# A change to a kernel

A Trainium2 kernel in Tile. Each change is traced through the code before it is run; then its result is given, and at the end why.

## The inputs

From the reference program:

~~~python
D_MODEL = 1024
BATCH = 1
SEQ = 512
DEPTH = 2
PLE_DIM = 256
EPS = 1e-6
MLA_HEADS = 4
MLA_Q_RANK = 384
MLA_KV_RANK = 256
MLA_NOPE = 128
MLA_ROPE = 64
MLA_V = 128
MLA_WIDTH = MLA_HEADS * MLA_V
ROPE_THETA = 10000.0
Q_BLOCK = 128
GLA_HEADS = 4
GLA_DK = 64
GLA_DV = 128
GLA_WIDTH = GLA_HEADS * GLA_DV
GLA_GATE_RANK = 16
GLA_TAU = 16.0
GLA_CHUNK = 64
D_MIX = MLA_WIDTH + GLA_WIDTH
IN_SPLITS = (
    MLA_Q_RANK,
    MLA_KV_RANK,
    MLA_ROPE,
    MLA_WIDTH,
    GLA_HEADS * GLA_DK,
    GLA_HEADS * GLA_DK,
    GLA_WIDTH,
    GLA_GATE_RANK,
    GLA_GATE_RANK,
    GLA_WIDTH,
)
D_IN = sum(IN_SPLITS)
HEAD_DIM = 64
N_ATTN_HEADS = 8
ATTN_WIDTH = N_ATTN_HEADS * HEAD_DIM
DILATED_PATTERNS = ((128, 1), (512, 4), (2048, 16))
NEG_INF = -1e30
N_DELTA_HEADS = 4
DELTA_DK = 128
DELTA_DV = 128
DELTA_K_WIDTH = N_DELTA_HEADS * DELTA_DK
DELTA_V_WIDTH = N_DELTA_HEADS * DELTA_DV
DELTA_CONV = 4
DELTA_CHUNK = 64
MIX_WIDTH = ATTN_WIDTH + DELTA_V_WIDTH
D_FF = 2816
def setup_inputs(seed=0):
    out = dict(first_inputs(seed))
    for name, value in second_inputs(seed + 1).items():
        if name != "x":
            out[name + "_2"] = value
    return out
def setup_inputs(seed=0):
    import zlib
    import numpy as np
    out = dict(_drawn_inputs(seed))
    spreads = {}
    factors = {'mla_q_norm': 8.0, 'mla_kv_norm': 8.0, 'ple_norm': 5.507, 'ffn_conv_b_2': 4.492}
    for name, (base, spread) in spreads.items():
        noise = np.random.default_rng([zlib.crc32(name.encode()), seed]).standard_normal(out[name].shape)
        drawn = base * np.exp(spread * noise) if base else spread * noise
        out[name] = __import__('jax').numpy.asarray(drawn.astype(out[name].dtype))
    for name, factor in factors.items():
        out[name] = (out[name] * factor).astype(out[name].dtype)
    return out
~~~

## The kernel

This version passes the check below. Parts that the changes do not touch are left out, as marked.

~~~python
from contextlib import ExitStack
import numpy as np
import concourse.bass as bass
import concourse.tile as tile
from concourse import mybir
F32 = mybir.dt.float32
F32R = mybir.dt.float32r
I32 = mybir.dt.int32
AF = mybir.ActivationFunctionType
ALU = mybir.AluOpType
AX = mybir.AxisListType
PSUM = bass.MemoryType.PSUM
DRAM = bass.MemoryType.DRAM
P = 128
SEQ = 512
NT = SEQ // P
D = 1024
KT = D // P
EPS = 1e-6
LAYERS = 2
# ... lines 21 to 23 left out
WR, WH, NRT = 2, 4, 4
# ... lines 25 to 32 left out
    same = (r[:, None] // 64) == (r[None, :] // 64)
    f = np.float32
    ident = np.eye(P, dtype=f)
# ... lines 36 to 46 left out
    eye16 = np.broadcast_to(np.eye(16, dtype=f), (P, 16, 16))
    ib, jb = i % 64, np.arange(64)[None, :]
    m16 = (ib // 32 == jb // 32) & (ib % 32 >= 16) & (jb % 32 < 16)
    m32 = (ib >= 32) & (jb < 32)
# ... lines 51 to 80 left out
def body(ctx, tc, a, out, plan, n1=LAYERS, n2=LAYERS, dbg=None):
# ... lines 82 to 84 left out
    def pool(name, stack, bufs=1, **kw):
        return stack.enter_context(tc.tile_pool(name=name, bufs=bufs, reuse_waits="tile", **kw))
# ... lines 87 to 91 left out
    sml = pool("sml", ctx, bufs=4)
    wk = pool("wk", ctx, bufs=2)
    dr = ctx.enter_context(tc.tile_pool(name="dr", bufs=2, space=DRAM))
    psum = ctx.enter_context(tc.tile_pool(name="psum", bufs=1, space=PSUM))
    banks, turn = {}, {}
    def deal(**roles):
        banks.clear()
        banks.update(roles)
    def bank(role):
        b = banks[role]
        i = turn[role] = (turn.get(role, -1) + 1) % len(b)
        return psum.tile([P, 512], F32, tag=f"b{b[i]}", name=f"ps_{role}")
    deal(mm=(0, 1, 2, 3), tr=(4, 5, 6, 7))
    ident = base.tile([P, P], F32, name="ident")
    powm = base.tile([P, 4], F32, name="powm")
    nc.gpsimd.memset(powm, -0.5)
    ones = base.tile([P, 4], F32, name="ones")
    nc.gpsimd.memset(ones, 1.0)
    off = [0]
    lead = [0]
    def take(n, pick):
# ... lines 113 to 115 left out
        with tc.high_priority(offset=lead[0]):
# ... lines 117 to 119 left out
            lo = wts.tile([P, 1024], F32R, tag="wl", name="wl", bufs=WH)
# ... lines 121 to 123 left out
    def take_n(name, l, cols, kts):
        c = len(cols)
        g = max(1, 1024 // c)
        res = []
        for i in range(0, len(kts), g):
            ks = kts[i:i + g]
            def pick(I, ks=ks):
                w = I[name][l][:, cols]
                return np.concatenate([w[k * P:(k + 1) * P] for k in ks], 1)
            hi, lo = take(c * len(ks), pick)
            for j in range(len(ks)):
                res.append((hi[:, j * c:(j + 1) * c], lo[:, j * c:(j + 1) * c]))
        return res
    def take_t(name, l, colsets, kt):
# ... lines 138 to 141 left out
        hi, lo = take(P * kt * len(colsets), pick)
        res = []
        for i in range(len(colsets)):
            res.append([(hi[:, (i * kt + k) * P:(i * kt + k + 1) * P],
                         lo[:, (i * kt + k) * P:(i * kt + k + 1) * P]) for k in range(kt)])
        return res
    def mm3(ps, l, r, start, stop):
        nc.tensor.matmul(ps, l[0], r[0], start=start, stop=False)
        nc.tensor.matmul(ps, l[0], r[1], start=False, stop=False)
        nc.tensor.matmul(ps, l[1], r[0], start=False, stop=stop)
    def cut(pair, sl):
        return pair[0][:, sl], pair[1][:, sl]
    def tsl(t, n=P):
        return slice(t * n, (t + 1) * n)
    def v4(ap):
        return ap.rearrange("p (t c) -> p t c", t=NT)
    def mid(ap, n):
        return ap.unsqueeze(1).to_broadcast([ap.shape[0], n, ap.shape[1]])
    def end(ap, n):
        return ap.unsqueeze(2).to_broadcast([P, ap.shape[1], n])
    late = []
    def flush():
# ... lines 164 to 169 stand in the diff
            pss = [bank("mm") for _ in range(NT)]
            for k in range(nk):
                for t in range(NT):
                    mm3(pss[t][:, :c], cut(xk[k], tsl(t)), w[k], k == 0, k == nk - 1)
            for t in range(NT):
                evac(t, pss[t])
            return
        for t in range(NT):
# ... lines 178 to 183 stand in the diff
            if t in then:
                then[t]()
    def t_out(w, xk, evac):
        nk = len(w)
# ... lines 188 to 193 stand in the diff
        pss = []
        banks["first"] = (0, 1, 2, 4)
        for t in range(NT):
            ps = bank("first")
            for k in range(KT):
                mm3(ps[:, :c], cut(xk[k], tsl(t)), w[k], k == 0, k == KT - 1)
            if late:
                late.pop(0)()
            if t in then:
                then[t]()
            pss.append(ps)
        return pss
    def t_out_halves(ws, xk):
        pss = [bank("mm") for _ in ws]
        for hf in range(2):
            sl = slice(hf * 256, hf * 256 + 256)
            for w, ps in zip(ws, pss):
                for k in range(len(w)):
                    mm3(ps[:, sl], w[k], cut(xk[k], sl), k == 0, k == len(w) - 1)
                flush()
        return pss
    def split(src, hi, lo):
        nc.scalar.copy(hi, src)
        nc.vector.tensor_tensor(lo, src, hi.bitcast(F32), ALU.subtract)
    def split_scaled(src, s, hi, lo):
        nc.scalar.activation(hi, src, AF.Copy, scale=s)
        nc.vector.scalar_tensor_tensor(lo, src, s, hi.bitcast(F32), ALU.mult, ALU.subtract)
    def flip(src, n=NT, role="tr", w=P):
        ps = bank(role)
        for j in range(n):
            nc.tensor.transpose(ps[:w, tsl(j)], src[:, tsl(j, w)], ident)
        return ps
    def rstd(ss, w, inv_n, pl=sml, bufs=4):
        r = pl.tile([P, 4], F32, tag="rstd", name="rstd", bufs=bufs)
        nc.gpsimd.tensor_scalar(r[:, :w], ss, inv_n, EPS, ALU.mult, ALU.add)
        r2 = sml.tile([P, 4], F32, tag="rstd2", name="rstd2")
        nc.gpsimd.tensor_tensor(r2[:, :w], r[:, :w], powm[:, :w], ALU.pow)
        return r2
    def sumsq(src, junk):
        ss = sml.tile([P, 1], F32, tag="ss", name="ss")
        nc.scalar.activation(junk, src, AF.Square, accum_out=ss)
        return ss
    H0, H1 = slice(0, 512), slice(512, 1024)
    def rstd2(halves, junk):
        ss = sml.tile([P, 2], F32, tag="ss2", name="ss2")
# ... lines 239 to 242 left out
        r2 = sml.tile([P, 1], F32, tag="r2o", name="r2o")
# ... lines 244 to 254 left out
    def act_tiles():
        xh = [acts.tile([P, 4, SEQ], F32R, tag="xh", name="xh", bufs=2) for _ in range(2)]
        xl = [acts.tile([P, 4, SEQ], F32R, tag="xl", name="xl", bufs=2) for _ in range(2)]
        return xh, xl
# ... lines 259 to 262 left out
    def klist(xt):
        xh, xl = xt
        return [(xh[k // 4][:, k % 4], xl[k // 4][:, k % 4]) for k in range(KT)]
    def norm_t(halves, gain, t, xt, pl=wk, bufs=2, r=None):
# ... lines 267 to 278 left out
    def tmp(n=512):
        return wk.tile([P, 512], F32, tag="th", name="th")[:, :n]
# ... lines 281 to 284 left out
        sv = src.rearrange("p h (s d) -> p h s d", s=2)
# ... lines 286 to 290 left out
        nc.scalar.activation(th, src, AF.Tanh, scale=0.5)
        nc.vector.scalar_tensor_tensor(dst, th, 1.0, src, ALU.add, ALU.mult)
    def heads(ap, h=4):
        return ap.rearrange("p (h d) -> p h d", h=h)
# ... lines 295 to 362 left out
    def layer1(l, xt, xd, CS, SN, cst, pss):
        scan, diag2, icst1, amask = cst
        lead[0] = 15
        xk = klist(xt)
# ... lines 367 to 374 left out
            def gt(tag, n):
                return pc.tile([P, SEQ], F32, tag=tag, name=tag, bufs=n)
# ... lines 377 to 468 left out
                S = pc.tile([P, 8, P], F32, tag="S", name="S", bufs=1)
# ... lines 470 to 483 left out
                    nc.tensor.matmul(o[:, tsl(t)], gs[h]["A"][:, t], gv[:, t, tsl(h)], start=t == 0, stop=False)
# ... lines 485 to 492 left out
                ss = sml.tile([P, 4], F32, tag="ss4", name="ss4")
# ... lines 494 to 627 left out
                    mx = sml.tile([P, 1], F32, tag="mx", name="mx")
                    nc.vector.tensor_reduce(mx, s, AX.X, ALU.max, negate=True)
                    e = pa.tile([P, 512], F32, tag="e", name="e", bufs=EB)
                    ls = sml.tile([P, 1], F32, tag="ls", name="ls")
# ... lines 632 to 646 left out
            def values(h, hf, pp):
                sl = slice(hf * 256, hf * 256 + 256)
                o = bank("o")[:, :256]
                for j in range(NT):
                    mm3(o, (vm[0][:, j, tsl(h)], vm[1][:, j, tsl(h)]), (pp[0][:, j], pp[1][:, j]), j == 0, j == NT - 1)
                y = pa.tile([P, 256], F32, tag="y", name="y", bufs=2)
                nc.vector.tensor_tensor(y, o, sga[:, h, sl], ALU.mult)
                split(y, yt[0][0][:, h, sl], yt[1][0][:, h, sl])
# ... lines 655 to 666 left out
        with ExitStack() as co:
# ... lines 668 to 673 left out
            for c in range(2):
                w = take_n("w_out", l, np.arange(c * 512, c * 512 + 512), range(KT))
                def ev(t, ps, c=c):
                    xs = x[:, t, c * 512:c * 512 + 512]
                    nc.vector.tensor_tensor(xs, ps, xs, ALU.add)
                    if c == 1:
                        with tc.high_priority(offset=0):
                            norm_t(two(x[:, t]), g, t, x2)
# ... lines 682 to 688 left out
            last = l == LAYERS - 1
# ... lines 690 to 693 left out
            for c in range(2):
                w = take_n("w_ple_gate", l, np.arange(c * 512, c * 512 + 512), range(KT))
                def ev(t, ps, c=c):
# ... lines 697 to 720 left out
    def block2(xt, xd, pss):
        with ExitStack() as c2:
# ... lines 723 to 727 left out
            for l in range(LAYERS):
                p_ = b2.tile([P, PAR2], F32, name=f"par2_{l}")
                nc.sync.dma_start(p_, a["par2"][l])
                par.append(p_)
                r_ = b2.tile([P, ROW2], F32, name=f"row2_{l}")
                nc.sync.dma_start(r_, a["row2"][l:l + 1, :].partition_broadcast(P))
                row.append(r_)
            dA = [dr.tile([P, 4, 256], F32, name=f"dA{l}", bufs=1) for l in range(LAYERS)]
            dT = [[dr.tile([P, 4, 256], F32, name=f"dT{l}{i}", bufs=1) for i in range(2)] for l in range(LAYERS)]
            zt = tmp()
            nc.gpsimd.memset(zt, 0.0)
            for l in range(n2):
                for d in dT[l]:
                    for g in range(2):
                        nc.sync.dma_start(d[:, 2 * g:2 * g + 2], zt.rearrange("p (h c) -> p h c", h=2))
            for l in range(n2):
                yk, mix0 = mix2(l, rt, xt, par[l], row[l], dA[l], dT[l], pss)
                xt, xd, pss = ffn2(l, rt, xd, par[l], yk, mix0)
        return xd
    def mix2(l, rt, xt, par, row, dA, dT, pss):
        lead[0] = 50
        xk = klist(xt)
# ... lines 750 to 756 stand in the diff
            def cc(n):
                return cst2[:, CST2[n][0]:CST2[n][0] + CST2[n][1]]
# ... lines 759 to 765 stand in the diff
                return ap.rearrange("p h t -> p (h t)")
            F, B = slice(0, 64), slice(64, 128)
            HF = (F, B)
            def b64(ap):
                return ap.rearrange("p (n c) -> p n c", c=64)
            d_gain, a_log, dt_b = row[:, 0:128], row[:, 128:132], row[:, 132:136]
            half_w = pm.tile([P, 48], F32, name="half_w")
            nc.vector.tensor_scalar(half_w, par[:, 0:48], 0.5, None, ALU.mult)
            banks["mm"] = (0, 1, 2, 4, 5, 6, 7)
            z = [rt() for _ in range(NT)]
            bb, aa = s16("bb"), s16("aa")
            for j in range(2):
                def ev(t, ps, j=j):
                    zs, th = z[t][:, tsl(j, 256)], tmp(256)
                    hs = slice(2 * j, 2 * j + 2)
                    silu2(ps[:, :256], th if j else zs, 256)
                    if j == 0:
                        nc.vector.scalar_tensor_tensor(heads(zs, 2), heads(zs, 2), 0.5, mid(d_gain, 2), ALU.mult, ALU.mult)
                        nc.vector.tensor_copy(bb[:, hs, t], ps[:, 256:258])
                        nc.vector.tensor_copy(aa[:, hs, t], ps[:, 258:260])
                        return
                    for i in range(2):
# ... lines 788 to 791 left out
                        nc.vector.tensor_copy(aa[o, hs, t], ps[i, 258:260])
                if j == 0:
                    for t in range(NT):
                        ev(t, pss[t])
                else:
                    n_out(z_w(l, j), xk, 260, ev)
            banks["mm"] = (0, 1, 2)
            beta, sp, e1, graw = s16("beta"), s16("sp"), s16("e1"), s16("graw")
            nc.scalar.activation(beta, bb, AF.Tanh, scale=0.5)
            nc.vector.tensor_scalar(beta, beta, 0.5, 0.5, ALU.mult, ALU.add)
            nc.vector.tensor_tensor(aa, aa, end(dt_b, NT), ALU.add)
            nc.scalar.activation(e1, aa, AF.Abs)
            nc.scalar.activation(e1, e1, AF.Exp, scale=-1.0)
            nc.scalar.activation(e1, e1, AF.Ln, bias=1.0)
            nc.vector.tensor_scalar(sp, aa, 0.0, None, ALU.max)
            nc.vector.tensor_tensor(sp, sp, e1, ALU.add)
            ea = pm.tile([P, 4], F32, name="ea")
            nc.scalar.activation(ea, a_log, AF.Exp)
            nc.vector.tensor_scalar(ea, ea, -1.0, None, ALU.mult)
            nc.vector.tensor_tensor(graw, sp, end(ea, NT), ALU.mult)
# ... lines 812 to 832 stand in the diff
            def chunks(ap):
                return ap.rearrange("p (t u c) -> p t u c", t=NT, u=2)
            def conv_silu_(m, ps, dst):
                acc = gt("cv", 5)
                nc.scalar.activation(acc, ps, AF.Copy, scale=half_w[:, 4 * m + 3:4 * m + 4])
                for j in range(1, 4):
                    nc.vector.scalar_tensor_tensor(acc[:, j:], ps[:, :SEQ - j], half_w[:, 4 * m + 3 - j:4 * m + 4 - j],
                                                   acc[:, j:], ALU.mult, ALU.add)
                th = tmp()
                nc.scalar.activation(th, acc, AF.Tanh)
                if m % 4 < 2:
                    nc.vector.scalar_tensor_tensor(dst, th, 1.0, acc, ALU.add, ALU.mult)
                else:
                    for u in range(2):
                        nc.vector.scalar_tensor_tensor(chunks(dst)[:, :, 1 - u], chunks(th)[:, :, u], 1.0,
                                                       chunks(acc)[:, :, u], ALU.add, ALU.mult)
            def dn(m, dst):
                w, = take_t("w_in_2", l, [o_[3] + np.arange(m * P, m * P + P)], KT)
                t_out(w, xk, lambda ps: conv_silu(m, ps, dst))
            low = {"A": 0, "qT": 0, "ET": 1, "kN": 1}
            def set4(tag, dt_=F32):
                if tag in low:
                    return op_tile(low[tag], tag, dt_)
                return pm.tile([P, 4, SEQ], dt_, tag=tag, name=tag, bufs=1)
            def rows(ap):
                return [ap[:, i] for i in range(4)]
# ... lines 859 to 866 stand in the diff
            def k_rows(h):
                nc.scalar.copy(kN[h], flip(kT[h]))
                sq = tmp()
                for t in range(NT):
                    nc.scalar.activation(sq[:, tsl(t)], kN[h][:, tsl(t)], AF.Square, accum_out=ssk[:, h, t:t + 1])
                rk = rstd(ssk[:, h], 4, 1.0)
# ... lines 873 to 883 stand in the diff
                    for p in HF:
# ... lines 885 to 930 stand in the diff
                        nc.tensor.matmul(ps[p, tsl(t, 64)], chunks(kT[h])[:, t, u], chunks(qT[h])[:, t, u],
                                         start=True, stop=True)
                for u, p in enumerate(HF):
                    nc.vector.tensor_tensor(chunks(ET_[p, h])[:, :, u], b64(ps[p]), b64(E[p, h // 2, tsl(h % 2, 256)]),
                                            ALU.mult)
# ... lines 936 to 1004 stand in the diff
                        for t in range(NT):
                            for p, b in zip(HF, ps):
# ... lines 1007 to 1013 stand in the diff
                        for j in range(2):
                            nc.scalar.activation(chunks(wT_[:, 2 * g + j])[:, :, u], b64(ps[:, tsl(j, 256)]), AF.Copy,
# ... lines 1016 to 1123 stand in the diff
                    mm3(ps, cut(klist(yt)[k], tsl(t)), wo[k], k == 0, k == KT - 1)
                nc.scalar.copy(mix0[t], ps)
            units = []
# ... lines 1127 to 1156 stand in the diff
            dbg(f"y2{l}", yt[0][0].bitcast(F32), [P, 4, SEQ])
            dbg(f"y2d{l}", yt[0][1].bitcast(F32), [P, 4, SEQ])
        return klist(yt), mix0
    PART = (14, 8)
    def ffn2(l, rt, xd, par, yk, mix0):
        with ExitStack() as cf:
            pf = pool(f"pf{l}", cf)
            deal(mm=(0, 1, 2, 3), tr=(4, 5, 6, 7))
            lead[0] = 80
# ... lines 1166 to 1171 left out
            def add_norm(t, m, g, src, dst):
                xs = pf.tile([P, D], F32, tag="xs", name="xs", bufs=2)
                nc.sync.dma_start(xs, src[:, t])
                r = rstd2(m, [tmp(), tmp()])
# ... lines 1176 to 1180 left out
            def ev(t, ps):
                m = [mix0[t], half()]
                nc.scalar.copy(m[1], ps)
                with tc.high_priority(offset=80):
                    add_norm(t, m, g1, xd, xm)
                    norm_t(m, g2, t, x2)
            n_out(take_n("w_out_2", l, np.arange(512, 1024), range(KT)), yk, 512, ev)
            xk = klist(x2)
            lead[0] = 5
            w0, b0 = 48, 48 + 132
            def conv(m, ps):
                acc = rt()
                nc.scalar.activation(acc, ps, AF.Identity, scale=par[:, w0 + 3 * m + 2:w0 + 3 * m + 3],
                                     bias=par[:, b0 + m:b0 + m + 1])
# ... lines 1195 to 1201 left out
            last = l == n2 - 1
            x3 = xo = pss = None
            for part, npair in enumerate(PART):
                hid = klist(act_tiles()) if part == 0 else []
                while len(hid) < npair:
                    hid.append((pf.tile([P, SEQ], F32R, tag="hh", name="hh", bufs=8),
# ... lines 1208 to 1230 left out
                for c in range(2):
                    w = take_n("ffn_w_out_2", l, np.arange(c * 512, c * 512 + 512), range(done, done + npair))
                    def ev(t, ps, c=c, part=part):
                        if part == 0:
                            nc.scalar.copy(fp[t][c], ps)
                            return
                        nc.vector.tensor_tensor(fp[t][c], fp[t][c], ps, ALU.add)
                        if c == 1:
                            with tc.high_priority(offset=40):
                                add_norm(t, fp[t], g3, xm, out if last else xo)
                                if not last:
                                    norm_t(fp[t], g4, t, x3)
# ... lines 1243 to 1296 left out
~~~

## The check

Each version is built for the chip and then run in the instruction-level simulator with its race detector on. The run must end, and the outputs must be finite and agree with the reference within bounds. A version can fail by a data race, a semaphore race, a deadlock, NaN or inf, wrong values, a read of memory that it has not written, or a refusal by the build. The simulator fills memory that was never written with NaN and refuses most reads of bytes that still belong to an earlier tile. Tile gives a tile its slot at its first write; tiles of one tag take their slots in the order in which the code first writes them, while other ready work may be reordered; a deadlock over slots is found when the kernel is built. The race detector takes semaphore waits and drains, with what follows from them, as order. Queue order serves between TensorE's matmuls and transposes, except in the row-tile case below; on another engine it does not order a compute instruction's write after an earlier compute instruction's read, whatever the distance. It also counts as data races, when nothing orders them, two engines on one PSUM bank and 32-partition quadrant, reads included; two matmuls from different row tiles of one tiling mode into one bank and quadrant; and two Pool instructions in which different Q7 cores both read or both write the same 16 partitions, the cores being counted from each operand's start partition. A wait on an engine's compute instruction covers its earlier compute instructions. Most reads of SBUF or PSUM bytes last written under another tensor's name are refused, padding included.

## Change 1, to the kernel above

~~~diff
--- before.py
+++ after.py
@@ -164,6 +164,21 @@
         with tc.high_priority(offset=0):
             while late:
                 late.pop(0)()
+    steps = []
+    def later(n, fn):
+        steps.append([n, fn])
+    def tick():
+        for s in steps:
+            s[0] -= 1
+        while True:
+            due = [s for s in steps if s[0] <= 0]
+            if not due:
+                return
+            steps.remove(due[0])
+            due[0][1]()
+    def settle():
+        while steps:
+            tick()
     def n_out(w, xk, c, evac, k_outer=False, then={}):
         nk = len(w)
         if k_outer:
@@ -178,6 +193,7 @@
             ps = bank("mm")
             for k in range(nk):
                 mm3(ps[:, :c], cut(xk[k], tsl(t)), w[k], k == 0, k == nk - 1)
+                tick()
             if late:
                 late.pop(0)()
             evac(t, ps)
@@ -188,6 +204,7 @@
         ps = bank("mm")
         for k in range(nk):
             mm3(ps, w[k], xk[k], k == 0, k == nk - 1)
+            tick()
         flush()
         evac(ps)
     def first(w, xk, c, then={}):
@@ -750,7 +767,8 @@
         rng, o_ = rng2, o2
         with ExitStack() as cm:
             pm = pool(f"pm{l}", cm)
-            deal(mm=(0, 1, 2), tr=(3,), d=(4, 5, 6, 7), pv=(4,), qv=(5,), dS=(6, 7), po=(5,),
+            cm.enter_context(tc.manual_schedule(engines={mybir.EngineType.PE}))
+            deal(mm=(0, 1, 2), tr=(3,), d=(4, 5, 6, 7), pv=(4,), qv=(5,), dS=(6, 7), po=(3,),
                  s=(0, 1, 4), pt=(2, 5), o=(3,), mo=(6, 7))
             cst2 = pm.tile([P, CONSTS["cst2"].shape[1]], F32, name="cst2")
             nc.sync.dma_start(cst2, a["cst2"])
@@ -759,7 +777,7 @@
             def gt(tag, n):
                 return pm.tile([P, SEQ], F32, tag=tag, name=tag, bufs=n)
             def dt():
-                return gt("dt", 6)
+                return gt("dt", 8)
             def s16(nm):
                 return pm.tile([P, 4, NT], F32, name=nm)
             def f16(ap):
@@ -812,21 +830,23 @@
             ngraw = s16("ngraw")
             nc.vector.tensor_scalar(ngraw, graw, -1.0, None, ALU.mult)
             decl = pm.tile([P, 4, NT, 2], F32, name="decl")
-            ps = bank("d")
-            nc.tensor.matmul(ps[:, 0:16], cc("tri"), f16(graw), start=True, stop=True)
-            nc.tensor.matmul(ps[:, 16:32], cc("same"), f16(graw), start=True, stop=True)
-            pd = ps[:, 32:64].rearrange("p (h t u) -> p h t u", h=4, u=2)
-            for u in range(2):
-                for g in range(2):
-                    hs = slice(2 * g, 2 * g + 2)
-                    nc.tensor.matmul(pd[:, hs, :, u ^ g], cc("same")[:, 64 * u:64 * u + 1].to_broadcast([P, P]),
-                                     graw[:, hs], start=True, stop=True)
             kd, eg = s16("kd"), s16("eg")
-            nc.vector.tensor_copy(f16(eg), ps[:, 0:16])
-            nc.vector.tensor_tensor(f16(kd), ps[:, 16:32], f16(eg), ALU.subtract)
-            nc.scalar.activation(kd, kd, AF.Exp)
-            nc.scalar.activation(eg, eg, AF.Exp)
-            nc.scalar.activation(decl, pd, AF.Exp)
+            def decays():
+                ps = bank("d")
+                nc.tensor.matmul(ps[:, 0:16], cc("tri"), f16(graw), start=True, stop=True)
+                nc.tensor.matmul(ps[:, 16:32], cc("same"), f16(graw), start=True, stop=True)
+                pd = ps[:, 32:64].rearrange("p (h t u) -> p h t u", h=4, u=2)
+                for u in range(2):
+                    for g in range(2):
+                        hs = slice(2 * g, 2 * g + 2)
+                        nc.tensor.matmul(pd[:, hs, :, u ^ g], cc("same")[:, 64 * u:64 * u + 1].to_broadcast([P, P]),
+                                         graw[:, hs], start=True, stop=True)
+                nc.vector.tensor_copy(f16(eg), ps[:, 0:16])
+                nc.vector.tensor_tensor(f16(kd), ps[:, 16:32], f16(eg), ALU.subtract)
+                nc.scalar.activation(kd, kd, AF.Exp)
+                nc.scalar.activation(eg, eg, AF.Exp)
+                nc.scalar.activation(decl, pd, AF.Exp)
+            later(6, decays)
             def conv_silu(m, ps, dst):
                 with tc.high_priority(offset=0):
                     conv_silu_(m, ps, dst)
@@ -859,8 +879,8 @@
             wT_, ET_, kN, qT = set4("A"), set4("ET"), rows(set4("kN")), rows(set4("qT"))
             nc.gpsimd.memset(ET_, 0.0)
             kT = rows(set4("kT"))
-            A = pm.tile([P, 2, SEQ], F32, name="A")
-            E = pm.tile([P, 2, SEQ], F32, name="E")
+            EA = set4("lo")
+            E, A = EA[:, 0:2], EA[:, 2:4]
             ssk, ssq = s16("ssk"), s16("ssq")
             sv, sa, sk = s16("sv"), s16("sa"), s16("sk")
             cq, cq2 = s16("cq"), s16("cq2")
@@ -873,11 +893,16 @@
                 nc.vector.tensor_tensor(sv[:, h], beta[:, h], rk[:, :4], ALU.mult)
                 nc.vector.tensor_tensor(sa[:, h], sv[:, h], rk[:, :4], ALU.mult)
                 nc.vector.tensor_tensor(sk[:, h], sa[:, h], eg[:, h], ALU.mult)
-            for h in range(4):
-                dn(4 + h, kT[h])
-                late.append(lambda h=h: k_rows(h))
+            def k_heads():
+                for h in range(4):
+                    dn(4 + h, kT[h])
+                    later(10, lambda h=h: k_rows(h))
+                    if h % 2:
+                        later(2 if h == 1 else 1, lambda g=h // 2: log_decays(g))
+                        later(11, lambda g=h // 2: k_scores(g))
             tri = cc("tri")
-            for g in range(2):
+            dk = [None, None]
+            def log_decays(g):
                 M = bank("d")
                 for i in range(8):
                     h, t, o = 2 * g + i // NT, i % NT, M[:, tsl(i, 64)]
@@ -885,46 +910,47 @@
                         nc.tensor.matmul(o[p], ngraw[:, h, t:t + 1].to_broadcast([P, 64]), tri[:, p], start=True, stop=False)
                     for p in HF:
                         nc.tensor.matmul(o[p], tri[:, p], graw[:, h, t:t + 1].to_broadcast([P, 64]), start=False, stop=True)
-                d = dt()
+                dk[g] = d = dt()
                 nc.vector.tensor_tensor(b64(d), b64(M), mid(cc("mask_ls"), 8), ALU.add)
                 nc.vector.scalar_tensor_tensor(b64(E[:, g]), b64(M), -1.0, mid(cc("mask_u"), 8), ALU.mult, ALU.add)
-                flush()
                 nc.scalar.activation(d, d, AF.Exp)
                 nc.scalar.activation(E[:, g], E[:, g], AF.Exp)
-                G = bank("d")
+            def k_scores(g):
+                G, d = bank("d"), dk[g]
                 for i in range(8):
                     for p in HF:
                         kc = chunks(kT[2 * g + i // NT])[:, i % NT, HF.index(p)]
                         nc.tensor.matmul(G[p, tsl(i, 64)], kc, kc, start=True, stop=True)
                 nc.vector.tensor_tensor(d, d, G, ALU.mult)
                 nc.vector.tensor_tensor(b64(A[:, g]), b64(d), end(f16(sa[:, 2 * g:2 * g + 2]), 64), ALU.mult)
-                nc.scalar.dma_start(dA[:, 2 * g:2 * g + 2], A[:, g].rearrange("p (h c) -> p h c", h=2))
+                nc.sync.dma_start(dA[:, 2 * g:2 * g + 2], A[:, g].rearrange("p (h c) -> p h c", h=2))
+                if g:
+                    invert()
             def diag(d, u):
                 row_ = 4 * 256
                 return bass.AP(d.tensor, d.offset + 16 * (u * row_ + u % 4), [[64, 16], [row_, 16], [1, 16]])
-            LR = dt().rearrange("p (b r c) -> p b r c", b=2, r=16)
-            Lb, Rb = LR[:, 0], LR[:, 1]
-            for u in range(8):
-                nc.scalar.dma_start(Lb[16 * u:16 * u + 16], diag(dA, u))
-            nc.sync.dma_start(Rb, a["eye16"])
-            tmpb = tmp(256).rearrange("p (r c) -> p r c", r=16)
-            for j in range(15):
-                n = 15 - j
-                tv = tmpb[:, :n, :j + 1]
-                nc.vector.tensor_tensor(tv, Lb[:, j + 1:, j:j + 1].to_broadcast([P, n, j + 1]),
-                                        Rb[:, j:j + 1, :j + 1].to_broadcast([P, n, j + 1]), ALU.mult)
-                nc.vector.tensor_tensor(Rb[:, j + 1:, :j + 1], Rb[:, j + 1:, :j + 1], tv, ALU.subtract)
-            nc.vector.tensor_copy(Lb, Rb.rearrange("p r c -> p c r"))
-            for u in range(8):
-                nc.scalar.dma_start(diag(dT[0], u), Rb[16 * u:16 * u + 16])
-                nc.scalar.dma_start(diag(dT[1], u), Lb[16 * u:16 * u + 16])
+            def invert():
+                LR = dt().rearrange("p (b r c) -> p b r c", b=2, r=16)
+                Lb, Rb = LR[:, 0], LR[:, 1]
+                for u in range(8):
+                    nc.sync.dma_start(Lb[16 * u:16 * u + 16], diag(dA, u))
+                nc.sync.dma_start(Rb, a["eye16"])
+                tmpb = tmp(256).rearrange("p (r c) -> p r c", r=16)
+                for j in range(15):
+                    n = 15 - j
+                    tv = tmpb[:, :n, :j + 1]
+                    nc.vector.tensor_tensor(tv, Lb[:, j + 1:, j:j + 1].to_broadcast([P, n, j + 1]),
+                                            Rb[:, j:j + 1, :j + 1].to_broadcast([P, n, j + 1]), ALU.mult)
+                    nc.vector.tensor_tensor(Rb[:, j + 1:, :j + 1], Rb[:, j + 1:, :j + 1], tv, ALU.subtract)
+                nc.vector.tensor_copy(Lb, Rb.rearrange("p r c -> p c r"))
+                for d, b in zip(dT, (Rb, Lb)):
+                    for u in range(8):
+                        nc.sync.dma_start(diag(d, u), b[16 * u:16 * u + 16])
+                merge_start()
             def q_rows(h):
-                sq = tmp()
-                nc.scalar.activation(sq, qT[h], AF.Square)
-                ps = bank("tr")
+                sq, ps = tmp(), flip(qT[h])
                 for t in range(NT):
-                    nc.tensor.matmul(ps[:, t:t + 1], sq[:, tsl(t)], ones[:, 0:1], start=True, stop=True)
-                nc.vector.tensor_copy(ssq[:, h], ps[:, 0:NT])
+                    nc.scalar.activation(sq[:, tsl(t)], ps[:, tsl(t)], AF.Square, accum_out=ssq[:, h, t:t + 1])
                 ps = bank("tr")[:, :256]
                 for t in range(NT):
                     for u, p in enumerate(HF):
@@ -936,69 +962,64 @@
                 rq = rstd(ssq[:, h], 4, 1.0)
                 nc.vector.tensor_scalar(cq[:, h], rq[:, :4], float(P ** -0.5), None, ALU.mult)
                 nc.vector.tensor_tensor(cq2[:, h], cq[:, h], cq[:, h], ALU.mult)
-            for h in range(4):
-                dn(h, qT[h])
-                late.append(lambda h=h: q_rows(h))
             vs = rows(set4("vs"))
-            for h in range(4):
-                vT = gt("cv", 5)
-                dn(8 + h, vT)
-                late.append(lambda h=h, vT=vT: nc.vector.tensor_tensor(v4(vs[h]), v4(flip(vT)), end(sv[:, h], P), ALU.mult))
-            lead[0] = 30
             aqT = pm.tile([P, 4, SEQ], F32, name="aqT")
             akT = pm.tile([P, 4, SEQ], F32, name="akT")
             av = pm.tile([P, NT, SEQ], F32, name="av")
             cs2 = gt("cs", 1)
             nc.sync.dma_start(cs2, a["rope"])
             cos, sin = v4(cs2[:, 0:256]), v4(cs2[:, 256:512])
-            for i, dst, s in ((0, aqT, 0.125), (1, akT, 1.0)):
-                def ev(t, ps, dst=dst, s=s):
+            w_v = []
+            def ev_a(dst, s):
+                def ev(t, ps):
                     r = gt("cv", 5)
                     rope(heads(ps, 8), cos[:, t], sin[:, t], heads(r, 8))
-                    nc.scalar.activation(dst[:, :, tsl(t)], v4(flip(r)), AF.Copy, scale=s)
-                n_out(take_n("w_in_2", l, rng(i), range(KT)), xk, 512, ev)
-            w_v = take_n("w_in_2", l, rng(2), range(KT))
+                    later(7, lambda: nc.scalar.activation(dst[:, :, tsl(t)], v4(flip(r)), AF.Copy, scale=s))
+                return ev
             def v_rows(t, role="mm"):
                 ps = bank(role)
                 for k in range(KT):
                     mm3(ps, cut(xk[k], tsl(t)), w_v[k], k == 0, k == KT - 1)
-                flush()
+                    tick()
                 nc.scalar.copy(av[:, t], ps)
-            for t in range(2):
-                v_rows(t)
-            yt = act_tiles()
             def halves(f):
                 ps = bank("d"), bank("d")
                 for i in range(8):
                     for p, b in zip(HF, ps):
                         f(i, p, b)
                 return tuple(zip(HF, ps))
-            def merges():
-                uN = pm.tile([P, NT, SEQ], F32, tag="kT", name="uN", bufs=1)
+            uN = []
+            def merge_start():
+                uN.append(pm.tile([P, NT, SEQ], F32, tag="kT", name="uN", bufs=1))
                 for g in range(2):
-                    T, TT = dt(), dt()
-                    for x, d in ((T, dT[0]), (TT, dT[1])):
-                        nc.scalar.dma_start(x.rearrange("p (h c) -> p h c", h=2), d[:, 2 * g:2 * g + 2])
-                    As = dt(), dt()
-                    for A_, m in zip(As, ("m16", "m32")):
-                        nc.gpsimd.tensor_tensor(b64(A_), b64(A[:, g]), mid(cc(m), 8), ALU.mult)
-                    for A_ in As:
-                        if A_ is As[1]:
-                            for j in range(2):
-                                ps = bank("d")
-                                for t in range(NT):
-                                    nc.tensor.transpose(ps[F, tsl(t)], TT[:, tsl(NT * j + t, 64)], ident)
-                                for u, p in enumerate(HF):
-                                    nc.scalar.copy(b64(T[p, tsl(j, 256)]), chunks(ps[F])[:, :, u])
-                        X = dt()
-                        for p, ps in halves(lambda i, p, b: nc.tensor.matmul(
-                                b[p, tsl(i, 64)], A_[p, tsl(i, 64)], TT[p, tsl(i, 64)], start=True, stop=True)):
-                            nc.scalar.copy(X[p], ps[p])
-                        for p, ps in halves(lambda i, p, b: nc.tensor.matmul(
-                                b[p, tsl(i, 64)], T[p, tsl(i, 64)], X[p, tsl(i, 64)], start=True, stop=True)):
-                            nc.vector.tensor_tensor(TT[p], TT[p], ps[p], ALU.subtract)
-                    Tk = dt()
+                    merge(g, 46 + 2 * g)
+            def merge(g, wait):
+                T, TT = dt(), dt()
+                for x, d in ((T, dT[0]), (TT, dT[1])):
+                    nc.sync.dma_start(x.rearrange("p (h c) -> p h c", h=2), d[:, 2 * g:2 * g + 2])
+                X, Tk = dt(), dt()
+                As = Tk, A[:, g]
+                for A_, m in zip(As, ("m16", "m32")):
+                    nc.gpsimd.tensor_tensor(b64(A_), b64(A[:, g]), mid(cc(m), 8), ALU.mult)
+                def left(A_):
+                    for p, ps in halves(lambda i, p, b: nc.tensor.matmul(
+                            b[p, tsl(i, 64)], A_[p, tsl(i, 64)], TT[p, tsl(i, 64)], start=True, stop=True)):
+                        nc.scalar.copy(X[p], ps[p])
+                def right():
+                    for p, ps in halves(lambda i, p, b: nc.tensor.matmul(
+                            b[p, tsl(i, 64)], T[p, tsl(i, 64)], X[p, tsl(i, 64)], start=True, stop=True)):
+                        nc.vector.tensor_tensor(TT[p], TT[p], ps[p], ALU.subtract)
+                def turn():
+                    for j in range(2):
+                        ps = bank("d")
+                        for t in range(NT):
+                            nc.tensor.transpose(ps[F, tsl(t)], TT[:, tsl(NT * j + t, 64)], ident)
+                        for u, p in enumerate(HF):
+                            nc.scalar.copy(b64(T[p, tsl(j, 256)]), chunks(ps[F])[:, :, u])
+                def last():
+                    right()
                     nc.vector.tensor_tensor(b64(Tk), b64(TT), end(f16(sk[:, 2 * g:2 * g + 2]), 64), ALU.mult)
+                def values_():
                     for j in range(2):
                         h = 2 * g + j
                         ps = bank("d"), bank("d")
@@ -1007,7 +1028,8 @@
                                 nc.tensor.matmul(b[p, tsl(t)], TT[p, tsl(NT * j + t, 64)], vs[h][p, tsl(t)],
                                                  start=True, stop=True)
                         for p, b in zip(HF, ps):
-                            nc.scalar.copy(uN[p, :, tsl(h)], v4(b[p]))
+                            nc.scalar.copy(uN[0][p, :, tsl(h)], v4(b[p]))
+                def keys():
                     for u, (p, ps) in enumerate(halves(lambda i, p, b: nc.tensor.matmul(
                             b[:, tsl(i, 64)], kN[2 * g + i // NT][p, tsl(i % NT)], Tk[p, tsl(i, 64)],
                             start=True, stop=True))):
@@ -1016,108 +1038,143 @@
                                                  scale=-1.0)
                     for h in (2 * g, 2 * g + 1):
                         nc.vector.tensor_tensor(v4(kN[h]), v4(kN[h]), end(kd[:, h], P), ALU.mult)
-                S = pm.tile([P, 4, P], F32, tag="S", name="S", bufs=3)
-                nc.gpsimd.memset(S, 0.0)
-                order = [(g, 2 * g + j) for j in range(2) for g in range(2)]
-                for t in range(NT):
-                    vn = gt("vn", 2)
-                    qv = bank("qv")
-                    for u in range(2):
-                        pv = bank("pv")
-                        for x, ps in ((wT_, pv), (None, qv)):
-                            for g, h in order:
-                                xh = qT[h] if x is None else x[:, h]
-                                nc.tensor.matmul(ps[HF[u ^ g], tsl(h)], chunks(xh)[:, t, u ^ g], S[:, h],
-                                                 start=True, stop=True)
-                            if x is not None:
-                                for g in range(2):
-                                    p, c = HF[u ^ g], tsl(g, 256)
-                                    nc.vector.tensor_tensor(vn[p, c], uN[p, t, c], pv[p, c], ALU.add)
-                        if 2 * t + u < 7:
-                            S_ = pm.tile([P, 4, P], F32, tag="S", name="S", bufs=3)
-                            nc.gpsimd.tensor_tensor(S_, S, end(decl[:, :, t, u], P), ALU.mult)
-                            dS = bank("dS"), bank("dS")
-                            for g, h in order:
-                                p = HF[u ^ g]
-                                nc.tensor.matmul(dS[g][:, tsl(h % 2)], kN[h][p, tsl(t)], vn[p, tsl(h)], start=True, stop=True)
-                            for g in range(2):
-                                Sg = S_[:, 2 * g:2 * g + 2]
-                                nc.vector.tensor_tensor(Sg, Sg, heads(dS[g][:, :256], 2), ALU.add)
-                            S = S_
-                    oN = uN[:, t]
-                    nc.vector.tensor_tensor(v4(oN), v4(qv), end(eg[:, :, t], P), ALU.mult)
-                    po = bank("po")
-                    for h in range(4):
-                        nc.tensor.matmul(po[:, tsl(h)], ET_[:, h, tsl(t)], vn[:, tsl(h)], start=True, stop=True)
-                    nc.vector.tensor_tensor(oN, oN, po, ALU.add)
-                    sq = dt()
-                    nc.scalar.activation(sq, oN, AF.Square)
-                    ss = sml.tile([P, 4], F32, tag="ss4", name="ss4")
-                    nc.vector.tensor_reduce(ss, v4(sq), AX.X, ALU.add)
-                    nc.vector.tensor_tensor(ss, ss, cq2[:, :, t], ALU.mult)
-                    r = rstd(ss, 4, 1.0 / P)
-                    r2 = sml.tile([P, 4], F32, tag="r2", name="r2")
-                    nc.vector.tensor_tensor(r2, r[:, :4], cq[:, :, t], ALU.mult)
-                    nc.vector.tensor_tensor(v4(oN), v4(oN), end(r2, P), ALU.mult)
-                    nc.vector.tensor_tensor(oN, oN, z[t], ALU.mult)
-                return uN
-            with tc.high_priority(offset=600):
-                oN = merges()
-            qe, qo = set4("A", F32R), set4("qT", F32R)
-            ke, ko, kl = set4("kN", F32R), set4("ET", F32R), set4("vs", F32R)
-            for own, oth, qx, kx in ((F, B, qe, ke), (B, F, qo, ko)):
-                nc.scalar.copy(kx[own], akT[own])
-                nc.sync.dma_start(kx[oth].bitcast(F32), kx[own].bitcast(F32))
-                nc.vector.tensor_tensor(kl[own], akT[own], kx[own].bitcast(F32), ALU.subtract)
-                nc.scalar.copy(qx[own], aqT[own])
-                nc.vector.tensor_tensor(qx[oth], aqT[own], qx[own].bitcast(F32), ALU.subtract)
+                    if g:
+                        later(3, scan_start)
+                for i, fn in enumerate((lambda: left(As[0]), right, turn, lambda: left(As[1]), last, values_, keys)):
+                    later(wait + 4 * i, fn)
+            order = [(g, 2 * g + j) for j in range(2) for g in range(2)]
+            Ss, vns, qvs = [], [], []
+            def state():
+                Ss.append(pm.tile([P, 4, P], F32, tag="S", name="S", bufs=3))
+                return Ss[-1]
+            def scan_start():
+                nc.gpsimd.memset(state(), 0.0)
+                chunk(0)
+            def chunk(n):
+                t, u = n // 2, n % 2
+                if u == 0:
+                    vns.append(gt("vn", 3))
+                    qvs.append(bank("qv"))
+                vn, qv, pv, S = vns[t], qvs[t], bank("pv"), Ss[n]
+                for g, h in order:
+                    nc.tensor.matmul(pv[HF[u ^ g], tsl(h)], chunks(wT_[:, h])[:, t, u ^ g], S[:, h], start=True, stop=True)
+                for g in range(2):
+                    p, c = HF[u ^ g], tsl(g, 256)
+                    nc.vector.tensor_tensor(vn[p, c], uN[0][p, t, c], pv[p, c], ALU.add)
+                for g, h in order:
+                    nc.tensor.matmul(qv[HF[u ^ g], tsl(h)], chunks(qT[h])[:, t, u ^ g], S[:, h], start=True, stop=True)
+                if n < 7:
+                    nc.gpsimd.tensor_tensor(state(), S, end(decl[:, :, t, u], P), ALU.mult)
+                    later(2, lambda: update(n))
+                else:
+                    later(4, lambda: delta_norm(NT - 1))
+                if u:
+                    nc.vector.tensor_tensor(v4(uN[0][:, t]), v4(qv), end(eg[:, :, t], P), ALU.mult)
+            def update(n):
+                t, u = n // 2, n % 2
+                vn, S_ = vns[t], Ss[n + 1]
+                dS = bank("dS"), bank("dS")
+                for g, h in order:
+                    p = HF[u ^ g]
+                    nc.tensor.matmul(dS[g][:, tsl(h % 2)], kN[h][p, tsl(t)], vn[p, tsl(h)], start=True, stop=True)
+                for g in range(2):
+                    Sg = S_[:, 2 * g:2 * g + 2]
+                    nc.vector.tensor_tensor(Sg, Sg, heads(dS[g][:, :256], 2), ALU.add)
+                if u == 0 and t:
+                    delta_norm(t - 1)
+                later(3, lambda: chunk(n + 1))
+            def delta_norm(t):
+                oN = uN[0][:, t]
+                po = bank("po")
+                for h in range(4):
+                    nc.tensor.matmul(po[:, tsl(h)], ET_[:, h, tsl(t)], vns[t][:, tsl(h)], start=True, stop=True)
+                nc.vector.tensor_tensor(oN, oN, po, ALU.add)
+                sq = dt()
+                nc.scalar.activation(sq, oN, AF.Square)
+                ss = sml.tile([P, 4], F32, tag="ss4", name="ss4")
+                nc.vector.tensor_reduce(ss, v4(sq), AX.X, ALU.add)
+                nc.vector.tensor_tensor(ss, ss, cq2[:, :, t], ALU.mult)
+                r = rstd(ss, 4, 1.0 / P)
+                r2 = sml.tile([P, 4], F32, tag="r2", name="r2")
+                nc.vector.tensor_tensor(r2, r[:, :4], cq[:, :, t], ALU.mult)
+                nc.vector.tensor_tensor(v4(oN), v4(oN), end(r2, P), ALU.mult)
+                nc.vector.tensor_tensor(oN, oN, z[t], ALU.mult)
+                if t == NT - 1:
+                    operands()
             def delta_out(t):
-                ps = flip(oN[:, t], role="po")
+                ps = flip(uN[0][:, t], role="po")
                 yh, yl = yt[0][1][:, :, tsl(t)], yt[1][1][:, :, tsl(t)]
                 split(v4(ps)[:, 0:2], yh[:, 0:2], yl[:, 0:2])
                 for i, o in (HF, HF[::-1]):
                     split(v4(ps)[:, 2:4, i], yh[:, 2:4, o], yl[:, 2:4, o])
+            qs, ks = [], []
+            def operands():
+                qs.extend([set4("A", F32R), set4("qT", F32R)])
+                ks.extend([(set4("kN", F32R), set4("vs", F32R)), (set4("ET", F32R), set4("lo", F32R))])
+                for own, oth, qx, (kx, lx) in ((F, B, qs[0], ks[0]), (B, F, qs[1], ks[1])):
+                    nc.scalar.copy(kx[own], akT[own])
+                    nc.sync.dma_start(kx[oth].bitcast(F32), kx[own].bitcast(F32))
+                    nc.vector.tensor_tensor(lx[own], akT[own], kx[own].bitcast(F32), ALU.subtract)
+                    nc.sync.dma_start(lx[oth].bitcast(F32), lx[own].bitcast(F32))
+                    nc.scalar.copy(qx[own], aqT[own])
+                    nc.vector.tensor_tensor(qx[oth], aqT[own], qx[own].bitcast(F32), ALU.subtract)
+            yt = []
+            k_heads()
+            for h in range(4):
+                dn(h, qT[h])
+                later(10, lambda h=h: q_rows(h))
+            for h in range(4):
+                vT = gt("cv", 5)
+                dn(8 + h, vT)
+                later(10, lambda h=h, vT=vT: nc.vector.tensor_tensor(v4(vs[h]), v4(flip(vT)), end(sv[:, h], P), ALU.mult))
+            lead[0] = 30
+            n_out(take_n("w_in_2", l, rng(0), range(KT)), xk, 512, ev_a(aqT, 0.125))
+            n_out(take_n("w_in_2", l, rng(1), range(KT)), xk, 512, ev_a(akT, 1.0))
+            w_v.extend(take_n("w_in_2", l, rng(2), range(KT)))
+            for t in range(NT):
+                v_rows(t)
+            settle()
+            yt.extend(act_tiles())
             lead[0] = 5
             lnc = gt("cs", 1)
             nc.sync.dma_start(lnc, a["lnc"])
             wo = []
             mix0 = [rt() for _ in range(NT)]
-            def scores(qt, hs, ls):
+            def scores(qt, hs):
                 with tc.high_priority(offset=0):
-                    return scores_(qt, hs, ls)
-            def scores_(qt, hs, ls):
+                    return scores_(qt, hs)
+            def scores_(qt, hs):
                 n = (qt + 1) * P
                 w = max(n, 256)
                 s = bank("s")
-                e = gt("dt", 6)
+                e = gt("dt", 8)
                 for i, h in enumerate(hs):
-                    own = (F, B)[h % 2]
-                    qx, kx = ((qe, ke), (qo, ko))[h % 2]
-                    q_, o_s = qx[:, h // 2, tsl(qt)], s[:, i * w:(i + 1) * w]
+                    kx, lx = ks[h % 2]
+                    q_, o_s = qs[h % 2][:, h // 2, tsl(qt)], s[:, i * w:(i + 1) * w]
                     nc.tensor.matmul(o_s, q_, kx[:, h // 2, :w], start=True, stop=False)
-                    nc.tensor.matmul(o_s, q_[own], kl[own, h // 2, :w], start=False, stop=True)
+                    nc.tensor.matmul(o_s, q_, lx[:, h // 2, :w], start=False, stop=True)
                     mx = sml.tile([P, 1], F32, tag="mx2", name="mx2", bufs=6)
+                    sm = sml.tile([P, 1], F32, tag="sm2", name="sm2", bufs=6)
                     eh = e[:, i * n:(i + 1) * n]
                     nc.vector.tensor_tensor_reduce(out=eh, in0=s[:, i * w:i * w + n], in1=lnc[:, SEQ - n:], op0=ALU.add,
                                                    op1=ALU.min, scale=-1.0, scalar=3e38, accum_out=mx)
-                    nc.scalar.activation(eh, eh, AF.Exp, scale=-1.0, bias=mx, accum_out=ls[:, h:h + 1])
+                    nc.scalar.activation(eh, eh, AF.Exp, scale=-1.0, bias=mx, accum_out=sm)
+                    nc.vector.reciprocal(sm, sm)
+                    nc.vector.tensor_scalar(eh, eh, sm, None, ALU.mult)
                 return e
             def weigh(qt, hs, e):
                 n = (qt + 1) * P * len(hs)
                 p_ = gt("cv", 5)
                 nc.scalar.copy(p_[:, :n], flip(e, n // P, role="pt")[:, :n])
                 return p_
-            def values(qt, hs, p_, o):
-                for i, h in enumerate(hs):
-                    for j in range(qt + 1):
-                        nc.tensor.matmul(o[:, tsl(h, 64)], p_[:, tsl(i * (qt + 1) + j)], av[:, j, tsl(h, 64)],
+            def values(qt, pair, o):
+                c = qt + 1
+                for j in range(c):
+                    for h, p_, i in pair:
+                        nc.tensor.matmul(o[tsl(h % 2, 64), tsl(h // 2)], av[:, j, tsl(h, 64)], p_[:, tsl(i * c + j)],
                                          start=j == 0, stop=j == qt)
-            def finish(qt, ls, o):
-                nc.vector.reciprocal(ls, ls)
-                y = gt("y", 2)
-                nc.vector.tensor_tensor(heads(y, 8), heads(o, 8), end(ls, 64), ALU.mult)
-                ps = flip(y, role="pt")
-                split(v4(ps), yt[0][0][:, :, tsl(qt)], yt[1][0][:, :, tsl(qt)])
+            def finish(qt, o):
+                split(v4(o), yt[0][0][:, :, tsl(qt)], yt[1][0][:, :, tsl(qt)])
             def project(t):
                 ps = bank("mo")
                 for k in range(KT):
@@ -1127,30 +1184,30 @@
             for qt in range(NT):
                 g = 2 if qt < 2 else 1
                 units += [(qt, tuple(range(h, h + g)), h + g == 8) for h in range(0, 8, g)]
-            st, per = {}, {}
-            D1, D2, IW = 2, 5, 9
-            IV = [2 + 2 * i for i in range(NT - 2)]
-            IO = range(6, 6 + 4)
+            st, per, pend = {}, {}, []
+            D1, D2, IW = 3, 5, 0
+            IO = range(2, 2 + NT)
             for i in range(len(units) + D2):
                 if i < len(units):
                     qt, hs, _ = units[i]
-                    if qt not in per:
-                        per[qt] = (sml.tile([P, 8], F32, tag="ls8", name="ls8", bufs=2), bank("o"))
-                    st[i] = scores(qt, hs, per[qt][0])
+                    st[i] = scores(qt, hs)
                 if 0 <= i - D1 < len(units):
                     qt, hs, _ = units[i - D1]
                     st[i - D1] = weigh(qt, hs, st[i - D1])
-                if i in IV:
-                    v_rows(2 + IV.index(i), "mo")
                 if i == IW:
                     wo.extend(take_n("w_out_2", l, np.arange(512), range(KT)))
                 if i in IO:
                     delta_out(IO.index(i))
                 if i - D2 >= 0:
                     qt, hs, end_ = units[i - D2]
-                    values(qt, hs, st[i - D2], per[qt][1])
+                    pend.extend((h, st[i - D2], j) for j, h in enumerate(hs))
+                    if len(pend) == 2:
+                        if qt not in per:
+                            per[qt] = bank("o")
+                        values(qt, pend, per[qt])
+                        pend.clear()
                     if end_:
-                        finish(qt, *per[qt])
+                        finish(qt, per[qt])
                         if qt:
                             project(qt - 1)
             project(NT - 1)
~~~

### Trace

**Step 1, hunks in order.**
- Helpers: `steps`, `later`, `tick` and `settle` form a countdown list held in Python.
- `n_out` and `t_out` call `tick()` once per k.
- `mix2`: `manual_schedule` on the PE; `po` moves from bank 5 to bank 3, which `tr` also uses.
- `dt` ring goes from 6 to 8 slots of 2 KiB.
- `decays` is deferred by 6 ticks.
- `A` and `E` become halves of one tile under tag `lo`.
- `k_heads`, `log_decays`, `k_scores` and `invert` are deferred functions, and their DMAs move to `nc.sync`.
- `q_rows` squares from a flipped PSUM tile with `accum_out`.
- `ev_a` defers the write of `aqT`/`akT` by 7 ticks. `v_rows` ticks.
- Merge is split into seven pieces per g. The scan is split into `chunk`, `update` and `delta_norm`; `vn` goes from 2 to 3 slots.
- `operands` is called from `delta_norm(3)`; it builds `qs` and `ks` on tags A, qT, kN, vs, ET and lo.
- The driver issues k, q, v, rng(0), rng(1), the v rows, then `settle()`.
- Attention: softmax is normalised before the transpose, values come out transposed, and `y` and `ls8` are gone.

**Step 2, the countdown.** `tick` first decrements every entry, then runs those at or below zero. An entry added while a due function runs is not decremented in that tick, so `later(n)` fires exactly n ticks on. `t_out` gives 8 ticks (`w` has KT = 8 entries), and `n_out` gives 4 × 8 = 32. The list is empty on entry to `mix2`, as layer1 registers nothing in the printed lines and the last `mix2` ends with `settle()`. The ticks of the z projection therefore move nothing.

**Step 3, decays and keys.** Is `eg` written before `k_rows` reads it? `decays` fires on tick 6 of `dn(4)`. `k_rows(0)` is registered after `dn(4)`; with 10 ticks it fires on tick 2 of `dn(6)`, so `eg` precedes it. `log_decays(0)` is registered after `dn(5)` with 2 and fires on that same tick. `k_scores(0)` with 11 fires on tick 3 of `dn(7)`; `k_rows(1)` fired on tick 2, so `sa[:, 0:2]` is present. For g = 1, `log_decays(1)` fires on tick 1 of `dn(0)`, `k_rows(2)` on tick 2 of it, and `k_rows(3)` on tick 2 of `dn(1)`. `k_scores(1)` fires on tick 3 of `dn(1)`. Both groups have their inputs.

**Step 4, a clock from merge_start.** `k_scores(1)` calls `invert()`, which ends in `merge_start()`, so time 0 is tick 3 of `dn(1)`. The ends then are: `dn(1)` 5, `dn(2)` 13, `dn(3)` 21, `dn(8)` 29, `dn(9)` 37, `dn(10)` 45, `dn(11)` 53, n_out of rng(0) 85, n_out of rng(1) 117, `v_rows` 149.

**Step 5, merges.** `later(wait + 4 * i, fn)` with wait 46 and 48 gives g = 0 at 46, 50, 54, 58, 62, 66, 70 and g = 1 two later. Does `values_` at 66 have `vs`? `vs[0]` and `vs[1]` are written at 39 and 47; at g = 1, time 68, `vs[3]` is needed and was written at 53 + 10 = 63. `uN` takes tag kT at its first write, at 66; the last reader of `kT`, `q_rows(3)`, runs at 31. E is last read there too. A's last use is `left(As[1])` at 60 for g = 1. The `dt` ring carries eight merge tiles in 8 slots, and dk0, dk1 and LR have had their last readers by then, so no slot waits on a later reader. The closures over `As`, `T` and `g` belong to each call of `merge`, and the local `turn` does not touch the outer dict.

**Step 6, scan and banks.** `keys` of g = 1 runs at 72 and registers `later(3, scan_start)`, so `chunk(0)` runs at 75. `chunk(n)` registers `update(n)` with 2, which registers `chunk(n + 1)` with 3: chunk n runs at 75 + 5n. Trips: chunk 0 at 75, chunk 3 at 90, chunk 7 at 110. The last merge use of banks 4 to 7 is at 72. `qv` holds bank 5 across two chunks while pv uses 4, dS uses 6 and 7, and po or tr uses 3; mm uses 0 to 2. No bank is requested while a holder still needs a later PE instruction. Three `S` slots suffice: `S_` takes one while only S is live.

**Step 7, the operand build.** `chunk(7)` registers `later(4, lambda: delta_norm(NT - 1))`, firing at 114. It ends with `if t == NT - 1: operands()`, which emits `nc.scalar.copy(kx[own], akT[own])` over all 512 columns of each of the four blocks. Is all of `akT` written by then? Its sole printed writer is `later(7, lambda: nc.scalar.activation(dst[:, :, tsl(t)], v4(flip(r)), ...))`, registered by `ev` of the rng(1) projection. That projection starts at 85, so the evacuations fall at 93, 101, 109 and 117, and the writes at 100, 108, 116 and 124. At 114 only t = 0 and t = 1 are written; columns 256:512 are not. For t = 3 the projection itself has not finished.

**Step 8, can scheduling repair this?** Tile derives dependencies from the order in which the accesses are traced. The copy comes earlier in the trace than the writes at 116 and 124, so those become writes after a read and are held behind it. `nc.vector.tensor_tensor(lx[own], akT[own], ...)` has the same gap. `aqT` is complete: its last evacuation is at 85 and its write at 92.

**Step 9, recount of the margin.** Neither `flush()` nor `late.pop` ticks, and no extra tick before the rng(1) projection exists in the printed lines. The gap is 10 ticks for t = 3 and 2 for t = 2, so an error of one would not close it.

**Step 10, the remaining places.** Scores pair `q_` (own high part, other half low part) with `kx` duplicated in both halves, and `lx` is now duplicated also, adding only the small low-by-low product. The values output uses `o[tsl(h % 2, 64), tsl(h // 2)]`, and `pend` collects two heads, an even and an odd one. `yt` is extended before `delta_out`. The ring changes come to +4 KiB for dt, +2 KiB for vn and −4 KiB for y; the total cannot be formed because other tiles are left out.

**Step 11, weighing.** No build-time cycle shows in the printed lines. The certain fault on every schedule is the read of `akT` columns 256:512 at tick 114, before their writes at 116 and 124. Those bytes hold either the NaN fill or an earlier tile's data, and both count as a read of unwritten memory. NaN spreading further would be a consequence of the same access. The forecast is a refused read.

Verdict before the run: it reads memory that it has not written, or goes out of bounds (chance of passing: 6 in 100).

### Result

The version read memory that it had not written, or went out of bounds.

~~~text
RuntimeError: Attempt to read data for sbuf tensor akT_6757 (id: 987) accessed memory that's potentially conflicting with
  - pj1_5836 (line 702, 
~~~

## Trying a fix

Step 7 found this fault. `akT_6757` in the message is the `akT` read by `operands()` at tick 114, before its t = 2 and t = 3 writes. The unwritten bytes still carry `pj1_5836`, whose place is line 702; the message is cut after that number.

~~~diff
--- before.py
+++ after.py
@@ -1100,6 +1100,4 @@
                 nc.vector.tensor_tensor(v4(oN), v4(oN), end(r2, P), ALU.mult)
                 nc.vector.tensor_tensor(oN, oN, z[t], ALU.mult)
-                if t == NT - 1:
-                    operands()
             def delta_out(t):
                 ps = flip(uN[0][:, t], role="po")
@@ -1135,4 +1133,5 @@
                 v_rows(t)
             settle()
+            operands()
             yt.extend(act_tiles())
             lead[0] = 5
~~~

After `settle()` the countdown list is empty, so all writes of `akT` and `aqT`, the scan's last reads of the reused tags and `delta_norm(3)` precede the build in the trace. No PE instruction moves, and no tile or slot is added. `qs` and `ks` are still filled before the first `scores`. The remaining risk is a second fault in the attention part or in left-out lines, which the refused read kept from running. Chance of passing: 77 in 100.

The patched version passed the check.

The run confirms that `akT` was the fault and that the printed changes pass together; the patched version was not run on a chip. The patch cures the fault: every `akT` write now precedes the build in the trace. It gives up issuing the build between the ticks of the projections: the call at 114 fell inside the rng(1) projection, which ends at 117. The code shows another place, right after the deferred `akT` write for t = 3 at 124.

## Why change 1 failed

The check refuses most reads of bytes that still belong to an earlier tile, the read of `akT` here among them, and Tile takes dependencies from trace order, so writes traced later cannot serve the read. Before the change, `ev` wrote `akT` directly and the operand lines followed both projections. By the code a chip would be harmed: keys of half the sequence would be built from stale bytes, and the later writes would never reach `kx` and `lx` (not run).

The trace in hindsight. The forecast was right, and by the real cause. Step 7 decided it, and the recount gives the same ticks, with gaps of 2 and 10.

Step 2 is false in one phrase: "the last `mix2` ends with `settle()`". `settle()` stands before `yt.extend(act_tiles())`, and the whole attention part follows. The list still stays empty, because no printed line there calls `later`. The left-out lines of layer1 cannot register anything either, since the change adds `later` and leaves those lines as they were.

The result settles the doubt in step 11 between NaN fill and an earlier tile: the bytes belonged to an earlier tile. The patched version bears out steps 5 and 6 for the check: neither the merge nor the scan order failed.

To carry over. When straight-line code becomes callbacks on a tick counter, put every producer and consumer on one clock and compare the last write with the first whole-tile read. A consumer fed by two independent chains has to be traced after the last access of each chain that it depends on.
